# A change to a kernel

A Trainium2 kernel in raw Bass. Each change is traced through the code before it is run; then its result is given, and at the end why.

## The inputs

From the reference program:

~~~python
D_MODEL = 1024
BATCH = 1
SEQ = 512
DEPTH = 1
ATT_HEADS = 8
ATT_KV_HEADS = 2
ATT_GROUP = ATT_HEADS // ATT_KV_HEADS
HEAD_DIM = 64
WINDOW = 128
BLOCK = 128
ATT_Q = ATT_HEADS * HEAD_DIM
ATT_KV = ATT_KV_HEADS * HEAD_DIM
RWKV_HEADS = 8
RWKV_HEAD = 64
RWKV_DIM = RWKV_HEADS * RWKV_HEAD
DECAY_LORA = 64
ICLR_LORA = 64
GATE_LORA = 128
N_DIR = 2
GN_EPS = 64e-5
N_BRANCH = 2
N_EXPERTS = 16
EXPERT_FF = 2048
CAPACITY = 2
RMS_EPS = 1e-6
SHIFT_DIM = 3 * RWKV_DIM + N_DIR * DECAY_LORA + N_DIR * ICLR_LORA + GATE_LORA
GATE_DIM = N_BRANCH * D_MODEL
IN_DIM = ATT_Q + 2 * ATT_KV + SHIFT_DIM + GATE_DIM
IN_OFFSETS = (ATT_Q, ATT_Q + ATT_KV, ATT_Q + 2 * ATT_KV, ATT_Q + 2 * ATT_KV + SHIFT_DIM)
RWKV_OFFSETS = (RWKV_DIM, 2 * RWKV_DIM, 3 * RWKV_DIM,
                3 * RWKV_DIM + N_DIR * DECAY_LORA,
                3 * RWKV_DIM + N_DIR * (DECAY_LORA + ICLR_LORA))
kernel_name = "hybrid_swa_rwkv7_ecmoe_adaln"
F32 = jnp.float32
~~~

The reference program's inputs, by name, type and shape:

~~~text
x: float32 [1, 512, 1024]
c: float32 [1, 1024]
norm1_g: float32 [1, 1024]
norm2_g: float32 [1, 1024]
ada_w: float32 [1, 1024, 6144]
ada_b: float32 [1, 6144]
w_in: float32 [1, 1024, 4736]
attn_sink: float32 [1, 8]
shift_mu: float32 [1, 2, 1920]
decay_w0: float32 [1, 2, 512]
decay_w2: float32 [1, 2, 64, 512]
iclr_a0: float32 [1, 2, 512]
iclr_a2: float32 [1, 2, 64, 512]
gate_g2: float32 [1, 128, 512]
k_k: float32 [1, 512]
k_a: float32 [1, 512]
r_k: float32 [1, 8, 64]
lnx_g: float32 [1, 512]
lnx_b: float32 [1, 512]
w_br_attn: float32 [1, 512, 1024]
w_br_rwkv: float32 [1, 512, 1024]
w_out: float32 [1, 1024, 1024]
router_w: float32 [1, 1024, 16]
exp_w_gate: float32 [1, 16, 1024, 2048]
exp_w_up: float32 [1, 16, 1024, 2048]
exp_w_down: float32 [1, 16, 2048, 1024]
final_g: float32 [1024]
~~~

## The kernel

This version passes the check below. Parts that the changes do not touch are left out, as marked.

~~~python
from contextlib import ExitStack
import concourse.bass as bass
from concourse import mybir
P = 128
D, T = 1024, 512
KC = D // P
TT = T // P
HEADS, KV_HEADS, HD = 8, 2, 64
WINDOW = 128
RH, RN = 8, 64
CH = RH * RN
PAIRS = RH // 2
DIRS = 2
CHUNK = 64
STEPS = T // CHUNK
SUB = 16
LORA = 64
FEAT = 3 * CH + 2 * DIRS * LORA + 128
FB = FEAT // P
QB = HEADS * HD // P
RAWB = QB + 2 + FB
GATEB = 2 * D // P
GATE_COL = RAWB * P
NE, FF = 16, 2048
SLOTS = 2 * T // NE
EPAIRS = NE // 2
FBLK = FF // P
RING = 12
PER_PAIR = 2 * 24
GN_EPS, RMS_EPS = 64e-5, 1e-6
NEG = -1e30
KB = 256
ALU = mybir.AluOpType
ACT = mybir.ActivationFunctionType
AX = mybir.AxisListType
F32 = mybir.dt.float32
MU0, MU1, W0, A0, KKC, KAC, RKC, LG, LB, N1, CC = 0, 15, 30, 38, 46, 50, 54, 58, 62, 66, 74
NPAR = 82
class Signal:
    def __init__(self, sem):
        self.sem, self.n = sem, 0
    def step(self, eng, ins):
        self.n += 1
        ins.then_inc(self.sem, 1)
        eng.wait_ge(self.sem, self.n)
def hybrid_layer(nc, x, c, norm1_g, norm2_g, ada_w, ada_b, w_in, attn_sink, shift_mu, decay_w0,
# ... lines 47 to 49 left out
    with ctx:
        def sb(name, cols, rows=P):
            return ctx.enter_context(nc.sbuf_tensor(name, [rows, cols], F32))[:, :]
        sems = {}
        def sem(name):
            if name not in sems:
                sems[name] = ctx.enter_context(nc.semaphore(name))
            return sems[name]
        mod_rows = nc.dram_tensor("mod_rows", (32, P), F32, kind="Internal").ap()
        gate_pre = nc.dram_tensor("gate_pre", (GATEB * P, T), F32, kind="Internal").ap()
        rank_rows = nc.dram_tensor("rank_rows", (NE, T), F32, kind="Internal").ap()
        gate_rows = nc.dram_tensor("gate_rows", (NE, T), F32, kind="Internal").ap()
        arena = sb("arena", 196 * KB)
        def at(kb, cols):
            return arena[:, int(kb * KB):int(kb * KB) + cols]
        ident = sb("ident", P)
        head_ones = sb("head_ones", P)
# ... lines 67 to 78 left out
        pcol = sb("pcol", NPAR)
# ... lines 80 to 83 left out
        mu_rest = sb("mu_rest", FB)
        one_minus_ka = sb("one_minus_ka", PAIRS)
        sinks = sb("sinks", HEADS)
        stat = sb("stat", 48)
        att_stat = sb("att_stat", 6 * HEADS)
        Pc = sb("Pc", STEPS * DIRS * PAIRS)
        LW, A_, KD, LC, E_ = (at(o, 16 * KB) for o in (0, 16, 32, 48, 64))
        hT = at(80, 16 * KB)
        attT, GG, BON = at(96, 8 * KB), at(104, 8 * KB), at(112, 8 * KB)
        Vt, Rt, Kt, KKt = at(120, 8 * KB), at(128, 8 * KB), at(136, 8 * KB), at(144, 8 * KB)
        X0 = 152
        x_in = LW
        raw = at(80 - 2 * RAWB, RAWB * T)
        ada_ring = [at(120 + 8 * s, 8 * KB) for s in range(4)]
        ada_acc = at(X0, 24 * KB)
        w_grp = [at(16, 16 * KB), at(96, 16 * KB)]
        par_rows, adab_rows, mod_rows_sb = at(X0 + 24, P), at(X0 + 25, P), at(X0 + 26, P)
        wd_t, ad_t, gd_t = (at(X0 + 24 + 2 * n, T) for n in range(3))
        w2_sb, a2_sb, g2_sb = (at(X0 + 30 + 2 * n, T) for n in range(3))
        kpad = at(X0, 2 * T)
# ... lines 104 to 106 left out
        o_nat = at(X0 + 18, T)
        q_scaled = at(112, QB * T)
        w_gate_ring = [at(66, 8 * KB), at(172, 8 * KB), at(180, 8 * KB)]
        gate_stage = [at(74 + 2 * n, T) for n in range(3)]
        names = ["al_bd", "be_bd", "ka_bd", "v_bd", "be_nat", "ka_nat", "v_natp", "AkT", "Qs",
                 "D1", "D1T", "Fm", "Pt", "D2", "D2T"]
        place = {"al_bd": X0, "be_bd": X0 + 4, "ka_bd": X0 + 8, "v_bd": X0 + 12}
# ... lines 114 to 121 left out
        def four(ap):
            return ap.rearrange("p (d m t) -> p d m t", d=DIRS, m=PAIRS)
        def bd(ap):
            return ap.rearrange("p (d m t) -> p d m t", d=DIRS, m=PAIRS)
        def by(ap, n):
            return ap.rearrange("p (n t) -> p n t", n=n)
        gates = at(128, 32 * KB)
        wba, wbr = at(80, 16 * KB), at(64, 16 * KB)
        wo = at(0, 32 * KB)
        rwT = at(32, 8 * KB)
# ... lines 132 to 134 left out
        x2 = at(96, 16 * KB)
        h2 = at(112, 16 * KB)
        macc = at(128, 16 * KB)
        s2b, sh2b, gt1b, gt2b = (at(144 + 4 * n, D) for n in range(4))
        n2b = at(176, D)
        h2T = at(176, 16 * KB)
# ... lines 141 to 151 left out
        router_sb = at(140, KC * NE)
        top8 = sb("top8", 8, NE)
        rankT = sb("rankT", TT * NE)
        psum = ctx.enter_context(nc.psum_tensor("psum", [P, 8 * 512], F32))[:, :]
        def bank(b):
            return psum[:, b * 512:(b + 1) * 512]
        def gates_out(eng):
            for b in range(3):
                eng.wait_ge(sem(f"gate_out{b}"), 16 * len(range(b, GATEB, 3)))
        def mod_columns(pe, lo, hi):
            pe.wait_ge(sem("ada_used"), KC if hi <= 16 else 3 * KC)
            pe.wait_ge(sem("pcol_ready"), 2)
            for b in range(lo, hi):
                ins = nc.tensor.matmul(psum[:, 256 + b:257 + b], ada_acc[:, b * P:(b + 1) * P],
                                       ones_col[:, 0:1], start=True, stop=True)
            ins.then_inc(sem("mod_mm"), 1)
        def shifted(f):
            if f < 12:
                return by((Rt, Kt, Vt)[f // 4], 4)[:, f % 4, :]
            return (wd_t, ad_t, gd_t)[f - 12]
# ... lines 172 to 177 left out
        def scan_bank(name, d):
            return bank(2 * products[name] + d)
        def scan_made(eng, i, name, d):
            which, names = ("scan_copies", copies) if name in copies else ("scan_vecs", vecs)
            eng.wait_ge(sem(which), 2 * len(names) * i + 2 * names.index(name) + d + 1)
        def scan_product(eng, i, name, d):
            eng.wait_ge(sem("scan_mm"), 2 * len(p_names) * (i + 1) + 2 * p_names.index(name) + d + 1)
# ... lines 185 to 187 left out
        def _(sp):
# ... lines 189 to 203 left out
            def ada_piece(n):
                if n >= 4:
                    sp.wait_ge(sem("ada_used"), n - 3)
                load(ada_ring[n % 4], ada_w[0, (n % KC) * P:(n % KC + 1) * P,
                                            (n // KC) * 2048:(n // KC + 1) * 2048], f"ada_in{n % 4}")
# ... lines 209 to 226 left out
            sp.wait_ge(sem("mod_rows_ready"), 1)
            load(mod_rows, mod_rows_sb[0:32, :], "mod_rows_out")
            sp.wait_ge(sem("shift_done"), FB)
# ... lines 230 to 239 left out
                sp.wait_ge(sem("gate_raw"), idx + 1)
                load(gate_pre[idx * P:(idx + 1) * P, :], gate_stage[idx % 3], f"gate_out{idx % 3}")
            sp.wait_ge(sem("gate_mm"), GATEB)
            load(by(wba, 4), w_br_attn[0].rearrange("(k p) n -> p k n", p=P), "wbr_in")
            gates_out(sp)
            sp.wait_ge(sem("scan_done"), 1)
            load(by(gates, GATEB), gate_pre.rearrange("(g p) t -> p g t", p=P), "gates_in")
# ... lines 247 to 249 left out
            def expert_chunk(i, j):
                kind, k, e = j // 16, (j % 16) // 2, j % 2
                if kind < 2:
                    w = exp_w_up if kind else exp_w_gate
                    src = w[0, bass.ds(2 * i + e, 1), k * P:(k + 1) * P, :].rearrange("o p n -> p (o n)")
                    load(ring[j % RING], src, f"ring{j % RING}_in")
                else:
                    src = exp_w_down[0, bass.ds(2 * i + e, 1), 2 * k * P:(2 * k + 2) * P, :] \
                        .rearrange("o (b p) n -> p (o b) n", p=P)
                    load(by(ring[j % RING], 2), src, f"ring{j % RING}_in")
# ... lines 260 to 262 left out
            sp.wait_ge(sem("mod_rows_out"), 16)
# ... lines 264 to 276 left out
            sp.wait_ge(sem("h2_ready"), TT)
# ... lines 278 to 283 left out
            def pair_rows(i):
                for e in range(2):
                    for dst, src in ((rank_b, rank_rows), (gate_b, gate_rows)):
                        load(dst[e * SLOTS:(e + 1) * SLOTS, :],
                             src[bass.ds(2 * i + e, 1), :].partition_broadcast(SLOTS), "pair_rows_in")
# ... lines 289 to 308 left out
        def _(pool):
            order = Signal(sem("pool_order"))
            s = lambda ins: order.step(pool, ins)
            def select(o, i, pattern, base, cm, fill, op=ALU.is_ge):
                s(nc.gpsimd.affine_select(out=o, in_=i, compare_op=op, fill=fill, base=base,
                                          pattern=pattern, channel_multiplier=cm))
# ... lines 315 to 355 left out
            for h in range(2):
                s(nc.gpsimd.iota(slot_col[h * 64:(h + 1) * 64, :], [[0, 1]], base=0, channel_multiplier=1,
                                 allow_small_or_imprecise_dtypes=True))
            pool.wait_ge(sem("dist_abs"), 1)
            select(neg_dist, neg_dist, [[1, 3 * P]], 0, -1, NEG)
            select(neg_dist, neg_dist, [[-1, 3 * P]], 2 * P, 1, NEG)
            pool.sem_inc(sem("consts_ready"), 1)
            pool.wait_ge(sem("prep_done"), 1)
            halves = half_sel.unsqueeze(1).unsqueeze(3).broadcast_to([P, PAIRS, 2, CHUNK])
            token = lambda i, d: bass.ds(pool.snap(i * CHUNK if d == 0 else (STEPS - 1) * CHUNK - i * CHUNK), CHUNK)
            ar = alrho.rearrange("p (d m w t) -> p d m w t", d=DIRS, m=PAIRS, w=2)
            with pool.Fori(0, STEPS) as i:
                toks = [token(i, d) for d in range(DIRS)]
                def spread(n, one, d):
                    return nc.gpsimd.tensor_tensor(
                        bd(tile[n])[:, d].rearrange("p m (h t) -> p m h t", h=2),
                        one.unsqueeze(2).broadcast_to([P, PAIRS, 2, CHUNK]), halves, ALU.mult)
# ... lines 373 to 386 left out
        def _(pe):
# ... lines 388 to 398 left out
                    pe.wait_ge(sem("proj_bank_free"), 1)
# ... lines 400 to 403 left out
            def project(dst_sem, grp, lhs, idx, mod8, free):
                pe.wait_ge(sem("proj_bank_free"), free)
                for k in range(KC):
                    ins = mm(bank(mod8), lhs(k), by(hT, KC)[:, k, :], start=(k == 0), stop=(k == KC - 1))
                ins.then_inc(sem(dst_sem), 1)
            def plain(g, j):
                return lambda k: by(w_grp[g], KC)[:, k, j * P:(j + 1) * P]
            pe.wait_ge(sem("proj_bank_free"), KC)
# ... lines 412 to 422 left out
            pe.wait_ge(sem("proj_bank_free"), KC + RAWB)
            mod_columns(pe, 16, 48)
            pe.wait_ge(sem("modT_ready"), 2)
            nc.tensor.transpose(bank(1)[0:32, 0:P], modT[:, 16:48], ident).then_inc(sem("modR"), 1)
# ... lines 427 to 444 left out
            pe.wait_ge(sem("mod_rows_ready"), 1)
# ... lines 446 to 448 left out
            pe.wait_ge(sem("kpad_ready"), 3)
# ... lines 450 to 472 left out
                def transpose_probs(h):
                    n = q * HEADS + h
                    pe.wait_ge(sem("probs_ready"), n + 1)
                    if n >= 2:
                        pe.wait_ge(sem("pT_ready"), n - 1)
                    for j in range(hi - lo):
                        ins = nc.tensor.transpose(bank(4 + n % 2)[:, j * P:(j + 1) * P],
                                                  p_all.rearrange("p (h t) -> p h t", h=HEADS)[:, h, j * P:(j + 1) * P], ident)
                    ins.then_inc(sem("pT_mm"), 1)
# ... lines 482 to 502 left out
            pe.wait_ge(sem("attT_ready"), TT)
            pe.wait_ge(sem("kk_sq"), 1)
            for m in range(PAIRS):
                mm(bank(m), head_ones, by(E_[:, 0:8 * KB], PAIRS)[:, m, :], start=True, stop=True) \
                    .then_inc(sem("kk_mm"), 1)
            pe.wait_ge(sem("bonus_in"), 1)
            for m in range(PAIRS):
                mm(bank(4 + m), head_ones, by(E_[:, 8 * KB:16 * KB], PAIRS)[:, m, :], start=True, stop=True) \
                    .then_inc(sem("bonus_mm"), 1)
            B = {n: bd(t) for n, t in tile.items()}
            S_bd = bd(state)
            ar = alrho.rearrange("p (d m x) -> p d m x", d=DIRS, m=PAIRS)
            Q = tile["Qs"].rearrange("p (d w m t) -> p w d m t", w=2, d=DIRS, m=PAIRS)
            pe.sem_inc(sem("scan_mm"), 2 * len(p_names))
            with pe.Fori(0, STEPS) as i:
                def product(name, waits, terms, width=P, signal=True, first=True, last=True):
                    for d in range(DIRS):
                        for w in waits:
# ... lines 521 to 531 left out
                def transposed(name, waits, src):
                    for d in range(DIRS):
                        for w in waits:
                            scan_made(pe, i, w, d) if w != "state_ready" else pe.wait_ge(sem(w), 2 * i + d + 1)
                        for m in range(PAIRS):
                            ins = nc.tensor.transpose(scan_bank(name, d)[:, m * P:(m + 1) * P],
                                                      B[src][:, d, m, :], ident)
                        ins.then_inc(sem("scan_mm"), 1)
                def t_(n):
                    return lambda d, m: B[n][:, d, m, :]
# ... lines 542 to 574 left out
            for m in range(PAIRS):
                mm(bank(4 + m), head_ones, by(yT[:, 8 * KB:16 * KB], PAIRS)[:, m, :], start=True, stop=True) \
                    .then_inc(sem("gn_var_mm"), 1)
            pe.wait_ge(sem("wbr_in"), 32)
            pe.wait_ge(sem("rwT_ready"), 1)
            pe.wait_ge(sem("gn_centred"), 1)
            pe.wait_ge(sem("gn_vare"), PAIRS)
            for m in range(KC):
                if m >= 4:
                    pe.wait_ge(sem("mixT_ready"), m - 3)
                for n, (w, src) in enumerate(((wba, attT), (wbr, rwT))):
                    for k in range(4):
                        ins = mm(bank(2 * (m % 4) + n), by(w, 4)[:, k, m * P:(m + 1) * P],
                                 by(src, 4)[:, k, :], start=(k == 0), stop=(k == 3))
                ins.then_inc(sem("mix_mm"), 1)
            pe.wait_ge(sem("wo_in"), 16)
            pe.wait_ge(sem("mixT_ready"), KC)
            for t in range(TT):
                for n in range(2):
                    for k in range(KC):
                        ins = mm(bank(2 * t + n), by(mixT, KC)[:, k, t * P:(t + 1) * P],
                                 by(wo, KC)[:, k, n * 512:(n + 1) * 512], start=(k == 0), stop=(k == KC - 1))
                ins.then_inc(sem("out_mm"), 1)
            pe.wait_ge(sem("h2_ready"), TT)
            for k in range(KC):
                if k >= 4:
                    pe.wait_ge(sem("h2T_ready"), k - 3)
                for t in range(TT):
                    ins = nc.tensor.transpose(bank(k % 4)[:, t * P:(t + 1) * P],
                                              by(h2, TT)[:, t, k * P:(k + 1) * P], ident)
                ins.then_inc(sem("h2T_mm"), 1)
            pe.wait_ge(sem("h2T_ready"), KC)
            pe.wait_ge(sem("rows_in"), 80)
            for t in range(TT):
                for k in range(KC):
                    ins = mm(bank(4 + t)[:, 0:NE], by(h2T, KC)[:, k, t * P:(t + 1) * P],
                             by(router_sb, KC)[:, k, :], start=(k == 0), stop=(k == KC - 1))
            ins.then_inc(sem("router_mm"), 1)
            pe.wait_ge(sem("aff_ready"), 1)
            for t in range(TT):
                ins = nc.tensor.transpose(bank(0)[0:NE, t * P:(t + 1) * P], by(aff, TT)[:, t, :], ident)
# ... lines 616 to 666 left out
        def _(act):
# ... lines 668 to 683 left out
            for idx in range(4):
                act.wait_ge(sem("proj_mm"), idx + 1)
                fn(rawb[:, idx, :], bank(idx), ACT.Copy).then_inc(sem("proj_bank_free"), 1)
            with act.Fori(0, 2) as it:
                for j in range(8):
                    act.wait_ge(sem("proj_mm"), 8 * it + 4 + j + 1)
                    fn(raw[:, bass.ds(8 * T * it + (4 + j) * T, T)], bank((4 + j) % 8), ACT.Copy) \
                        .then_inc(sem("proj_bank_free"), 1)
            act.wait_ge(sem("proj_mm"), 21)
            fn(rawb[:, 20, :], bank(4), ACT.Copy).then_inc(sem("proj_bank_free"), 1)
            act.wait_ge(sem("ada_used"), 3 * KC)
            act.wait_ge(sem("mu_ready"), 1)
            act.wait_ge(sem("mod_rows_out"), 16)
            act.wait_ge(sem("proj_bank_free"), KC + RAWB)
            for f in range(FB):
                fn(shifted(f), rawb[:, QB + 2 + f, :], ACT.Copy, scale=mu_rest[:, f:f + 1]) \
                    .then_inc(sem("shift_0"), 1)
            act.wait_ge(sem("shift_done"), FB)
            fn(wd_t, wd_t, ACT.Tanh).then_inc(sem("lora_x"), 1)
            fn(gd_t, gd_t, ACT.Sigmoid).then_inc(sem("lora_x"), 1)
# ... lines 704 to 719 left out
            def gate_out(idx):
                act.wait_ge(sem("gate_mm"), idx + 1)
                if idx >= 3:
                    act.wait_ge(sem(f"gate_out{idx % 3}"), 16 * (idx // 3))
                fn(gate_stage[idx % 3], bank(2 + idx % 2), ACT.Copy).then_inc(sem("gate_raw"), 1)
            act.wait_ge(sem("lora_mm"), 20)
            for q in range(TT):
# ... lines 727 to 737 left out
                fn(by(attT, 4)[:, :, q * P:(q + 1) * P], by(bank(7), 4), ACT.Copy) \
                    .then_inc(sem("attT_ready"), 1)
            act.wait_ge(sem("kk_raw"), 1)
            gates_out(act)
            fn(E_[:, 0:8 * KB], KKt, ACT.Square).then_inc(sem("kk_sq"), 1)
            for m in range(PAIRS):
                act.wait_ge(sem("kk_mm"), m + 1)
                fn(by(E_[:, 0:8 * KB], PAIRS)[:, m, :], bank(m), ACT.Sqrt).then_inc(sem("kk_norm"), 1)
            act.wait_ge(sem("bonus_mm"), 4)
            act.wait_ge(sem("kk_done"), 1)
            fn(E_, LC, ACT.Exp).then_inc(sem("exp_lc"), 1)
            fn(LW, LW, ACT.Exp).then_inc(sem("exp_lcw"), 1)
            act.wait_ge(sem("exp_lc"), 1)
            fn(LC, LC, ACT.Exp, scale=-1.0).then_inc(sem("exp_neg"), 1)
            act.sem_inc(sem("y_free"), 2)
            yv = four(yT)
            B = {n: bd(t) for n, t in tile.items()}
            with act.Fori(0, STEPS) as i:
                def copy_out(name, dst):
                    for d in range(DIRS):
                        scan_product(act, i, name, d)
                        fn(B[dst][:, d], by(scan_bank(name, d), PAIRS), ACT.Copy).then_inc(sem("scan_copies"), 1)
# ... lines 760 to 770 left out
                for d in range(DIRS):
                    tok = bass.ds(i * CHUNK if d == 0 else (STEPS - 1) * CHUNK - i * CHUNK, CHUNK)
                    scan_product(act, i, "Y", d)
                    fn(yv[:, d, :, tok], by(scan_bank("Y", d)[:, 0:PAIRS * CHUNK], PAIRS), ACT.Copy) \
                        .then_inc(sem("y_free"), 1)
            act.wait_ge(sem("gn_centred"), 1)
            fn(yT[:, 8 * KB:16 * KB], yT[:, 0:8 * KB], ACT.Square).then_inc(sem("gn_sq"), 1)
            act.wait_ge(sem("gn_vare"), 4)
            fn(gn_tmp, gn_tmp, ACT.Sqrt).then_inc(sem("gn_std"), 1)
            act.wait_ge(sem("gates_in"), 16)
            for n in range(4):
                g = gates[:, n * 2048:(n + 1) * 2048]
                fn(g, g, ACT.Sigmoid).then_inc(sem("gate_ready"), 1)
            for t in range(TT):
                act.wait_ge(sem("x2_ready"), t + 1)
                fn(at(180, D), by(x2, TT)[:, t, :], ACT.Square, accum_out=stat[:, 8 + t:9 + t]) \
                    .then_inc(sem("x2_sq"), 1)
                act.wait_ge(sem("x2_sq"), t + 1)
            act.wait_ge(sem("x2_ms"), 1)
            fn(stat[:, 16:20], stat[:, 12:16], ACT.Sqrt).then_inc(sem("x2_rms"), 1)
            act.wait_ge(sem("h2_ready"), TT)
            for k in range(KC):
                act.wait_ge(sem("h2T_mm"), k + 1)
                fn(by(h2T, KC)[:, k, :], bank(k % 4), ACT.Copy).then_inc(sem("h2T_ready"), 1)
            act.wait_ge(sem("lg_ready"), 1)
            fn(affs, affs, ACT.Exp).then_inc(sem("aff_exp"), 1)
            act.wait_ge(sem("affT_mm"), 1)
            fn(affT, bank(0)[0:NE, :], ACT.Copy).then_inc(sem("affT_ready"), 1)
            with act.Fori(0, EPAIRS) as i:
                for g in range(2):
                    act.wait_ge(sem("xe_mm"), 2 * i + g + 1)
                    fn(xeT[:, g * 512:(g + 1) * 512], bank(g), ACT.Copy).then_inc(sem("xe_ready"), 1)
                act.wait_ge(sem("ring_used"), PER_PAIR * i + 16)
                for n in range(4):
# ... lines 805 to 818 left out
        def _(dve):
# ... lines 820 to 822 left out
            dve.wait_ge(sem("params_T"), 2)
            v.tensor_copy(pcol, psum[:, 0:NPAR]).then_inc(sem("pcol_ready"), 1)
            v.tensor_copy(adab, psum[:, 128:176]).then_inc(sem("pcol_ready"), 1)
            dve.wait_ge(sem("pcol_ready"), 2)
            s(v.tensor_tensor(mu_rest, pcol[:, MU0:MU0 + FB], pcol[:, MU1:MU1 + FB], ALU.add))
            v.tensor_scalar(mu_rest, mu_rest, -1.0, 1.0, ALU.mult, ALU.add).then_inc(sem("mu_ready"), 1)
            s(v.tensor_scalar(one_minus_ka, pcol[:, KAC:KAC + 4], -1.0, 1.0, ALU.mult, ALU.add))
            dve.wait_ge(sem("sig_c"), 1)
            s(v.tensor_tensor(cond, pcol[:, CC:CC + KC], stat[:, 0:KC], ALU.mult))
# ... lines 832 to 835 left out
            def ada(n):
                dve.wait_ge(sem(f"ada_in{n % 4}"), 16 * (n // 4 + 1))
                k, part = n % KC, ada_acc[:, (n // KC) * 2048:(n // KC + 1) * 2048]
                if k == 0:
                    ins = v.tensor_scalar(part, ada_ring[n % 4], cond[:, 0:1], None, ALU.mult)
                else:
                    dve.wait_ge(sem("ada_used"), n)
                    ins = v.scalar_tensor_tensor(part, ada_ring[n % 4], cond[:, k:k + 1], part, ALU.mult, ALU.add)
                ins.then_inc(sem("ada_used"), 1)
            def rstd(src, ms_sem, rms_sem, base):
                v.tensor_scalar(stat[:, base + 4:base + 8], stat[:, base:base + 4], 1.0 / D, RMS_EPS,
                                ALU.mult, ALU.add).then_inc(sem(ms_sem), 1)
                dve.wait_ge(sem(rms_sem), 1)
                return v.reciprocal(stat[:, base + 12:base + 16], stat[:, base + 8:base + 12])
# ... lines 850 to 855 left out
            dve.wait_ge(sem("mod_mm"), 1)
# ... lines 857 to 860 left out
            for k in range(KC):
                dve.wait_ge(sem("xT"), k + 1)
                v.tensor_scalar(by(hT, KC)[:, k, :], bank(k % 7 + 1), s1[:, k:k + 1], modT[:, k:k + 1],
                                ALU.mult, ALU.add).then_inc(sem("proj_bank_free"), 1)
            for n in range(KC, 3 * KC):
                ada(n)
            dve.sem_inc(sem("w2_free"), 1)
            dve.wait_ge(sem("mod_mm"), 2)
            v.tensor_tensor(modT[:, 16:48], psum[:, 272:304], adab[:, 16:48], ALU.add) \
                .then_inc(sem("modT_ready"), 1)
            dve.wait_ge(sem("modR"), 1)
            v.tensor_copy(mod_rows_sb[0:32, :], bank(1)[0:32, 0:P]).then_inc(sem("mod_rows_ready"), 1)
            rawb = by(raw, RAWB)
            for f in [12, 13, 14] + list(range(12)):
                dve.wait_ge(sem("shift_0"), FB)
                p = rawb[:, QB + 2 + f, :]
                o = shifted(f)
                s(v.scalar_tensor_tensor(o[:, 1:T], p[:, 0:T - 1], pcol[:, MU0 + f:MU0 + f + 1], o[:, 1:T],
                                         ALU.mult, ALU.add))
                v.scalar_tensor_tensor(o[:, 0:T - 1], p[:, 1:T], pcol[:, MU1 + f:MU1 + f + 1], o[:, 0:T - 1],
                                       ALU.mult, ALU.add).then_inc(sem("shift_done"), 1)
            dve.wait_ge(sem("mod_mm"), 2)
            q_all = raw[:, 0:QB * T]
            v.tensor_scalar(q_scaled, q_all, HD ** -0.5, None, ALU.mult).then_inc(sem("kpad_ready"), 1)
            dve.wait_ge(sem("consts_ready"), 1)
            for h in range(2):
                ins = v.tensor_scalar(by(kpad, 2)[:, h, :], rawb[:, QB, :], half_sel[:, h:h + 1], None, ALU.mult)
            ins.then_inc(sem("kpad_ready"), 1)
            dve.wait_ge(sem("vT"), 1)
            v.tensor_copy(v_nat, bank(7)).then_inc(sem("kpad_ready"), 1)
# ... lines 891 to 947 left out
                    .then_inc(sem("o_ready"), 1)
            dve.wait_ge(sem("attT_mm"), TT)
            dve.sem_inc(sem("kk_raw"), 1)
            gates_out(dve)
            bon = E_[:, 8 * KB:16 * KB]
            s(v.tensor_tensor(bon, KD[:, 0:2048], KD[:, 2048:4096], ALU.add))
            for m in range(PAIRS):
                s(v.scalar_tensor_tensor(by(bon, 4)[:, m, :], by(Rt, 4)[:, m, :], pcol[:, RKC + m:RKC + m + 1],
                                         by(bon, 4)[:, m, :], ALU.mult, ALU.mult))
            dve.sem_inc(sem("bonus_in"), 1)
            dve.wait_ge(sem("kk_norm"), 4)
            nrm = E_[:, 0:8 * KB]
            s(v.tensor_scalar(nrm, nrm, 1e-12, None, ALU.max))
            s(v.reciprocal(nrm, nrm))
            s(v.tensor_tensor(KKt, KKt, nrm, ALU.mult))
            for m in range(PAIRS):
                dve.wait_ge(sem("bonus_mm"), m + 1)
                s(v.tensor_tensor(by(BON, 4)[:, m, :], bank(4 + m), by(Vt, 4)[:, m, :], ALU.mult))
            dve.sem_inc(sem("kk_done"), 1)
            for d in range(DIRS):
                h = slice(d * 2048, (d + 1) * 2048)
                s(v.tensor_tensor(A_[:, h], A_[:, h], KKt, ALU.mult))
            dve.wait_ge(sem("exp_lc"), 1)
            pcv = Pc.rearrange("p (s d m) -> p d m s", s=STEPS, d=DIRS)
            e5 = E_.rearrange("p (d m s t) -> p d m s t", d=DIRS, m=PAIRS, s=STEPS)
            s(v.tensor_copy(pcv[:, 0], e5[:, 0, :, :, CHUNK - 1]))
            for st in range(STEPS):
                s(v.tensor_copy(pcv[:, 1, :, st], e5[:, 1, :, STEPS - 1 - st, 0]))
            for d in range(DIRS):
                h = slice(d * 2048, (d + 1) * 2048)
                s(v.tensor_tensor(E_[:, h], E_[:, h], Rt, ALU.mult))
            dve.wait_ge(sem("exp_lcw"), 1)
            for d in range(DIRS):
                h = slice(d * 2048, (d + 1) * 2048)
                s(v.scalar_tensor_tensor(LW[:, h], LW[:, h], -1.0, KKt, ALU.mult, ALU.mult))
            dve.wait_ge(sem("exp_neg"), 1)
            s(v.tensor_tensor(A_, A_, LC, ALU.mult))
            s(v.tensor_tensor(KD, KD, LC, ALU.mult))
            dve.sem_inc(sem("prep_done"), 1)
            B = {n: bd(t) for n, t in tile.items()}
            S_bd = bd(state)
            s(v.memset(state, 0.0))
            dve.sem_inc(sem("state_ready"), 2)
            Q = tile["Qs"].rearrange("p (d w m t) -> p w d m t", w=2, d=DIRS, m=PAIRS)
            with dve.Fori(0, STEPS) as i:
                def masked(name, dst, mask):
                    for d in range(DIRS):
                        scan_product(dve, i, name, d)
                        v.tensor_tensor(B[dst][:, d], by(scan_bank(name, d), PAIRS),
                                        mask[:, d * P:(d + 1) * P].unsqueeze(1).broadcast_to([P, PAIRS, P]),
                                        ALU.mult).then_inc(sem("scan_vecs"), 1)
                def masked_halves(name, dst, mask):
                    for d in range(DIRS):
                        scan_product(dve, i, name, d)
                        v.tensor_tensor(B[dst][:, d].rearrange("p m (h t) -> p m h t", h=2),
                                        by(scan_bank(name, d), PAIRS)[:, :, 0:CHUNK].unsqueeze(2)
                                        .broadcast_to([P, PAIRS, 2, CHUNK]),
                                        by(mask[:, d * P:(d + 1) * P], 2).unsqueeze(1)
                                        .broadcast_to([P, PAIRS, 2, CHUNK]),
                                        ALU.mult).then_inc(sem("scan_vecs"), 1)
                def masked_rho(name, w):
                    for d in range(DIRS):
                        scan_product(dve, i, name, d)
                        v.tensor_tensor(Q[:, w, d], by(scan_bank(name, d), PAIRS)[:, :, CHUNK:2 * CHUNK],
                                        mask_QT[:, d * 64:(d + 1) * 64].unsqueeze(1)
                                        .broadcast_to([P, PAIRS, CHUNK]),
                                        ALU.mult).then_inc(sem("scan_vecs"), 1)
                def plus(name, dst, add):
                    for d in range(DIRS):
                        scan_product(dve, i, name, d)
                        v.tensor_tensor(B[dst][:, d], by(scan_bank(name, d), PAIRS), B[add][:, d], ALU.add) \
                            .then_inc(sem("scan_vecs"), 1)
# ... lines 1020 to 1056 left out
            dve.sem_inc(sem("gn_centred"), 1)
# ... lines 1058 to 1060 left out
                    .then_inc(sem("gn_vare"), 1)
# ... lines 1062 to 1068 left out
            s(v.tensor_tensor(rwT, rwT, BON, ALU.add))
            v.tensor_tensor(rwT, rwT, GG, ALU.mult).then_inc(sem("rwT_ready"), 1)
            tmp = [at(40, T), at(42, T)]
            gv = by(gates, GATEB)
            dve.wait_ge(sem("gate_ready"), 4)
            for m in range(KC):
                dve.wait_ge(sem("mix_mm"), m + 1)
                if m:
                    dve.wait_ge(sem("mixT_ready"), m)
                s(v.tensor_tensor(tmp[0], gv[:, m, :], bank(2 * (m % 4)), ALU.mult))
                s(v.tensor_tensor(tmp[1], gv[:, KC + m, :], bank(2 * (m % 4) + 1), ALU.mult))
                v.tensor_tensor(by(mixT, KC)[:, m, :], tmp[0], tmp[1], ALU.add).then_inc(sem("mixT_ready"), 1)
            dve.wait_ge(sem("rows_in"), 80)
            t1 = at(128, D)
            for t in range(TT):
                dve.wait_ge(sem("out_mm"), t + 1)
                if t:
                    dve.wait_ge(sem("x2_ready"), t)
                s(v.tensor_tensor(t1, psum[:, 1024 * t:1024 * t + 1024], gt1b, ALU.mult))
                v.tensor_tensor(by(x2, TT)[:, t, :], by(x2, TT)[:, t, :], t1, ALU.add) \
                    .then_inc(sem("x2_ready"), 1)
            dve.wait_ge(sem("n2_in"), 16)
            s(v.scalar_tensor_tensor(s2b, s2b, 1.0, n2b, ALU.add, ALU.mult))
            dve.wait_ge(sem("x2_sq"), TT)
            s(rstd(None, "x2_ms", "x2_rms", 8))
            for t in range(TT):
                s(v.scalar_tensor_tensor(by(h2, TT)[:, t, :], by(x2, TT)[:, t, :], stat[:, 20 + t:21 + t], s2b,
                                         ALU.mult, ALU.mult))
                v.tensor_tensor(by(h2, TT)[:, t, :], by(h2, TT)[:, t, :], sh2b, ALU.add) \
                    .then_inc(sem("h2_ready"), 1)
            dve.wait_ge(sem("router_mm"), 1)
            lg = psum[:, 2048:4096].rearrange("p (t n) -> p t n", t=TT)[:, :, 0:NE]
            mx = stat[:, 40:44]
            s(v.tensor_reduce(mx, lg, AX.X, ALU.max))
            v.tensor_tensor(by(affs, TT), lg, mx.unsqueeze(2).broadcast_to([P, TT, NE]), ALU.subtract) \
# ... lines 1104 to 1161 left out
_INS = ["x", "c", "norm1_g", "norm2_g", "ada_w", "ada_b", "w_in", "attn_sink", "shift_mu", "decay_w0",
        "decay_w2", "iclr_a0", "iclr_a2", "gate_g2", "k_k", "k_a", "r_k", "lnx_g", "lnx_b", "w_br_attn",
        "w_br_rwkv", "w_out", "router_w", "exp_w_gate", "exp_w_up", "exp_w_down", "final_g"]
def kernel(**inputs):
# ... lines 1166 to 1171 left out
    for name in _INS:
        a = _np.ascontiguousarray(inputs[name])
        arrays[f"in_{name}_dram"] = a
        args.append(nc.dram_tensor(f"in_{name}_dram", a.shape, _mybir.dt.from_np(a.dtype), kind="ExternalInput").ap())
    args.append(nc.dram_tensor("out_dram", (1, T, D), F32, kind="ExternalOutput").ap())
# ... lines 1177 to 1180 left out
~~~

## The check

Each version is built for the chip and then run in the instruction-level simulator with its race detector on. The run must end, and the outputs must be finite and agree with the reference within bounds. A version can fail by a data race, a semaphore race, a deadlock, NaN or inf, wrong values, a read of memory that it has not written, or a refusal by the build. The simulator fills memory that was never written with NaN and refuses most reads of bytes that still belong to an earlier tile.

## Change 1, to the kernel above

~~~diff
--- before.py
+++ after.py
@@ -97,7 +97,7 @@
         ada_ring = [at(120 + 8 * s, 8 * KB) for s in range(4)]
         ada_acc = at(X0, 24 * KB)
         w_grp = [at(16, 16 * KB), at(96, 16 * KB)]
-        par_rows, adab_rows, mod_rows_sb = at(X0 + 24, P), at(X0 + 25, P), at(X0 + 26, P)
+        par_rows, adab_rows, mod_rows_sb = at(X0 + 24, P), at(X0 + 25, P), at(118, P)
         wd_t, ad_t, gd_t = (at(X0 + 24 + 2 * n, T) for n in range(3))
         w2_sb, a2_sb, g2_sb = (at(X0 + 30 + 2 * n, T) for n in range(3))
         kpad = at(X0, 2 * T)
@@ -107,6 +107,7 @@
         o_nat = at(X0 + 18, T)
         q_scaled = at(112, QB * T)
         w_gate_ring = [at(66, 8 * KB), at(172, 8 * KB), at(180, 8 * KB)]
+        head_rk = at(X0 + 18, PAIRS * P)
         gate_stage = [at(74 + 2 * n, T) for n in range(3)]
         names = ["al_bd", "be_bd", "ka_bd", "v_bd", "be_nat", "ka_nat", "v_natp", "AkT", "Qs",
                  "D1", "D1T", "Fm", "Pt", "D2", "D2T"]
@@ -360,6 +361,18 @@
             select(neg_dist, neg_dist, [[1, 3 * P]], 0, -1, NEG)
             select(neg_dist, neg_dist, [[-1, 3 * P]], 2 * P, 1, NEG)
             pool.sem_inc(sem("consts_ready"), 1)
+            pool.wait_ge(sem("kk_raw"), 1)
+            bon = at(X0 + 8, 8 * KB)
+            s(nc.gpsimd.tensor_tensor(bon, KD[:, 0:2048], KD[:, 2048:4096], ALU.add))
+            s(nc.gpsimd.tensor_tensor(bon, bon, Rt, ALU.mult))
+            pool.sem_inc(sem("bonus_in"), 1)
+            pool.wait_ge(sem("exp_lc"), 1)
+            pool.wait_ge(sem("Pc_ready"), 1)
+            for d in range(DIRS):
+                h = slice(d * 2048, (d + 1) * 2048)
+                s(nc.gpsimd.tensor_tensor(E_[:, h], E_[:, h], Rt, ALU.mult))
+            pool.wait_ge(sem("exp_neg"), 1)
+            s(nc.gpsimd.tensor_tensor(KD, KD, LC, ALU.mult))
             pool.wait_ge(sem("prep_done"), 1)
             halves = half_sel.unsqueeze(1).unsqueeze(3).broadcast_to([P, PAIRS, 2, CHUNK])
             token = lambda i, d: bass.ds(pool.snap(i * CHUNK if d == 0 else (STEPS - 1) * CHUNK - i * CHUNK), CHUNK)
@@ -503,11 +516,11 @@
             pe.wait_ge(sem("attT_ready"), TT)
             pe.wait_ge(sem("kk_sq"), 1)
             for m in range(PAIRS):
-                mm(bank(m), head_ones, by(E_[:, 0:8 * KB], PAIRS)[:, m, :], start=True, stop=True) \
+                mm(bank(m), head_ones, by(at(X0, 8 * KB), PAIRS)[:, m, :], start=True, stop=True) \
                     .then_inc(sem("kk_mm"), 1)
-            pe.wait_ge(sem("bonus_in"), 1)
+            pe.wait_ge(sem("bonus_in"), 2)
             for m in range(PAIRS):
-                mm(bank(4 + m), head_ones, by(E_[:, 8 * KB:16 * KB], PAIRS)[:, m, :], start=True, stop=True) \
+                mm(bank(4 + m), head_rk[:, m * P:(m + 1) * P], by(at(X0 + 8, 8 * KB), PAIRS)[:, m, :], start=True, stop=True) \
                     .then_inc(sem("bonus_mm"), 1)
             B = {n: bd(t) for n, t in tile.items()}
             S_bd = bd(state)
@@ -575,41 +588,56 @@
             for m in range(PAIRS):
                 mm(bank(4 + m), head_ones, by(yT[:, 8 * KB:16 * KB], PAIRS)[:, m, :], start=True, stop=True) \
                     .then_inc(sem("gn_var_mm"), 1)
+            def branch(w, src, b, m):
+                for k in range(4):
+                    ins = mm(bank(b), by(w, 4)[:, k, m * P:(m + 1) * P], by(src, 4)[:, k, :],
+                             start=(k == 0), stop=(k == 3))
+                return ins
+            pe.wait_ge(sem("gn_centred"), 1)
+            pe.wait_ge(sem("wbr_in"), 16)
+            for m in range(4):
+                branch(wba, attT, m, m)
             pe.wait_ge(sem("wbr_in"), 32)
+            pe.wait_ge(sem("gn_vare"), PAIRS)
             pe.wait_ge(sem("rwT_ready"), 1)
-            pe.wait_ge(sem("gn_centred"), 1)
-            pe.wait_ge(sem("gn_vare"), PAIRS)
             for m in range(KC):
                 if m >= 4:
                     pe.wait_ge(sem("mixT_ready"), m - 3)
-                for n, (w, src) in enumerate(((wba, attT), (wbr, rwT))):
-                    for k in range(4):
-                        ins = mm(bank(2 * (m % 4) + n), by(w, 4)[:, k, m * P:(m + 1) * P],
-                                 by(src, 4)[:, k, :], start=(k == 0), stop=(k == 3))
-                ins.then_inc(sem("mix_mm"), 1)
+                    branch(wba, attT, m % 4, m)
+                branch(wbr, rwT, 4 + m % 4, m).then_inc(sem("mix_mm"), 1)
             pe.wait_ge(sem("wo_in"), 16)
             pe.wait_ge(sem("mixT_ready"), KC)
-            for t in range(TT):
+            def out_proj(t):
                 for n in range(2):
                     for k in range(KC):
                         ins = mm(bank(2 * t + n), by(mixT, KC)[:, k, t * P:(t + 1) * P],
                                  by(wo, KC)[:, k, n * 512:(n + 1) * 512], start=(k == 0), stop=(k == KC - 1))
                 ins.then_inc(sem("out_mm"), 1)
-            pe.wait_ge(sem("h2_ready"), TT)
-            for k in range(KC):
-                if k >= 4:
-                    pe.wait_ge(sem("h2T_ready"), k - 3)
-                for t in range(TT):
-                    ins = nc.tensor.transpose(bank(k % 4)[:, t * P:(t + 1) * P],
+            def h2_transposed(t):
+                pe.wait_ge(sem("h2_ready"), t + 1)
+                for k in range(KC):
+                    ins = nc.tensor.transpose(bank(2 * t + k // 4)[:, (k % 4) * P:(k % 4 + 1) * P],
                                               by(h2, TT)[:, t, k * P:(k + 1) * P], ident)
                 ins.then_inc(sem("h2T_mm"), 1)
-            pe.wait_ge(sem("h2T_ready"), KC)
+            def router(t):
+                pe.wait_ge(sem("h2T_ready"), t + 1)
+                for k in range(KC):
+                    ins = mm(bank(2 * t)[:, 0:NE], by(h2T, KC)[:, k, t * P:(t + 1) * P],
+                             by(router_sb, KC)[:, k, :], start=(k == 0), stop=(k == KC - 1))
+                ins.then_inc(sem("router_mm"), 1)
+            out_proj(0)
+            out_proj(1)
             pe.wait_ge(sem("rows_in"), 80)
-            for t in range(TT):
-                for k in range(KC):
-                    ins = mm(bank(4 + t)[:, 0:NE], by(h2T, KC)[:, k, t * P:(t + 1) * P],
-                             by(router_sb, KC)[:, k, :], start=(k == 0), stop=(k == KC - 1))
-            ins.then_inc(sem("router_mm"), 1)
+            h2_transposed(0)
+            out_proj(2)
+            router(0)
+            h2_transposed(1)
+            out_proj(3)
+            router(1)
+            h2_transposed(2)
+            router(2)
+            h2_transposed(3)
+            router(3)
             pe.wait_ge(sem("aff_ready"), 1)
             for t in range(TT):
                 ins = nc.tensor.transpose(bank(0)[0:NE, t * P:(t + 1) * P], by(aff, TT)[:, t, :], ident)
@@ -691,13 +719,6 @@
                         .then_inc(sem("proj_bank_free"), 1)
             act.wait_ge(sem("proj_mm"), 21)
             fn(rawb[:, 20, :], bank(4), ACT.Copy).then_inc(sem("proj_bank_free"), 1)
-            act.wait_ge(sem("ada_used"), 3 * KC)
-            act.wait_ge(sem("mu_ready"), 1)
-            act.wait_ge(sem("mod_rows_out"), 16)
-            act.wait_ge(sem("proj_bank_free"), KC + RAWB)
-            for f in range(FB):
-                fn(shifted(f), rawb[:, QB + 2 + f, :], ACT.Copy, scale=mu_rest[:, f:f + 1]) \
-                    .then_inc(sem("shift_0"), 1)
             act.wait_ge(sem("shift_done"), FB)
             fn(wd_t, wd_t, ACT.Tanh).then_inc(sem("lora_x"), 1)
             fn(gd_t, gd_t, ACT.Sigmoid).then_inc(sem("lora_x"), 1)
@@ -738,13 +759,11 @@
                 fn(by(attT, 4)[:, :, q * P:(q + 1) * P], by(bank(7), 4), ACT.Copy) \
                     .then_inc(sem("attT_ready"), 1)
             act.wait_ge(sem("kk_raw"), 1)
-            gates_out(act)
-            fn(E_[:, 0:8 * KB], KKt, ACT.Square).then_inc(sem("kk_sq"), 1)
+            fn(at(X0, 8 * KB), KKt, ACT.Square).then_inc(sem("kk_sq"), 1)
             for m in range(PAIRS):
                 act.wait_ge(sem("kk_mm"), m + 1)
-                fn(by(E_[:, 0:8 * KB], PAIRS)[:, m, :], bank(m), ACT.Sqrt).then_inc(sem("kk_norm"), 1)
-            act.wait_ge(sem("bonus_mm"), 4)
-            act.wait_ge(sem("kk_done"), 1)
+                fn(by(at(X0, 8 * KB), PAIRS)[:, m, :], bank(m), ACT.Sqrt).then_inc(sem("kk_norm"), 1)
+            gates_out(act)
             fn(E_, LC, ACT.Exp).then_inc(sem("exp_lc"), 1)
             fn(LW, LW, ACT.Exp).then_inc(sem("exp_lcw"), 1)
             act.wait_ge(sem("exp_lc"), 1)
@@ -781,17 +800,21 @@
             for n in range(4):
                 g = gates[:, n * 2048:(n + 1) * 2048]
                 fn(g, g, ACT.Sigmoid).then_inc(sem("gate_ready"), 1)
+            def h2_out(t):
+                act.wait_ge(sem("h2T_mm"), t + 1)
+                fn(by(h2T, KC)[:, :, t * P:(t + 1) * P], by(psum[:, 1024 * t:1024 * (t + 1)], KC), ACT.Copy) \
+                    .then_inc(sem("h2T_ready"), 1)
             for t in range(TT):
                 act.wait_ge(sem("x2_ready"), t + 1)
-                fn(at(180, D), by(x2, TT)[:, t, :], ACT.Square, accum_out=stat[:, 8 + t:9 + t]) \
+                if t:
+                    act.wait_ge(sem("x2_sq"), t)
+                fn(at(132, D), by(x2, TT)[:, t, :], ACT.Square, accum_out=stat[:, 8 + t:9 + t]) \
                     .then_inc(sem("x2_sq"), 1)
-                act.wait_ge(sem("x2_sq"), t + 1)
-            act.wait_ge(sem("x2_ms"), 1)
-            fn(stat[:, 16:20], stat[:, 12:16], ACT.Sqrt).then_inc(sem("x2_rms"), 1)
-            act.wait_ge(sem("h2_ready"), TT)
-            for k in range(KC):
-                act.wait_ge(sem("h2T_mm"), k + 1)
-                fn(by(h2T, KC)[:, k, :], bank(k % 4), ACT.Copy).then_inc(sem("h2T_ready"), 1)
+                act.wait_ge(sem("x2_ms"), t + 1)
+                fn(stat[:, 16 + t:17 + t], stat[:, 12 + t:13 + t], ACT.Sqrt).then_inc(sem("x2_rms"), 1)
+                if t:
+                    h2_out(t - 1)
+            h2_out(TT - 1)
             act.wait_ge(sem("lg_ready"), 1)
             fn(affs, affs, ACT.Exp).then_inc(sem("aff_exp"), 1)
             act.wait_ge(sem("affT_mm"), 1)
@@ -825,7 +848,7 @@
             v.tensor_copy(adab, psum[:, 128:176]).then_inc(sem("pcol_ready"), 1)
             dve.wait_ge(sem("pcol_ready"), 2)
             s(v.tensor_tensor(mu_rest, pcol[:, MU0:MU0 + FB], pcol[:, MU1:MU1 + FB], ALU.add))
-            v.tensor_scalar(mu_rest, mu_rest, -1.0, 1.0, ALU.mult, ALU.add).then_inc(sem("mu_ready"), 1)
+            s(v.tensor_scalar(mu_rest, mu_rest, -1.0, 1.0, ALU.mult, ALU.add))
             s(v.tensor_scalar(one_minus_ka, pcol[:, KAC:KAC + 4], -1.0, 1.0, ALU.mult, ALU.add))
             dve.wait_ge(sem("sig_c"), 1)
             s(v.tensor_tensor(cond, pcol[:, CC:CC + KC], stat[:, 0:KC], ALU.mult))
@@ -865,20 +888,22 @@
             for n in range(KC, 3 * KC):
                 ada(n)
             dve.sem_inc(sem("w2_free"), 1)
+            dve.wait_ge(sem("ada_used"), 3 * KC)
+            rawb = by(raw, RAWB)
+            for f in range(FB):
+                dve.wait_ge(sem("proj_bank_free"), KC + QB + 2 + f + 1)
+                p = rawb[:, QB + 2 + f, :]
+                o = shifted(f)
+                s(v.tensor_scalar(o, p, mu_rest[:, f:f + 1], None, ALU.mult))
+                s(v.scalar_tensor_tensor(o[:, 1:T], p[:, 0:T - 1], pcol[:, MU0 + f:MU0 + f + 1], o[:, 1:T],
+                                         ALU.mult, ALU.add))
+                v.scalar_tensor_tensor(o[:, 0:T - 1], p[:, 1:T], pcol[:, MU1 + f:MU1 + f + 1], o[:, 0:T - 1],
+                                       ALU.mult, ALU.add).then_inc(sem("shift_done"), 1)
             dve.wait_ge(sem("mod_mm"), 2)
             v.tensor_tensor(modT[:, 16:48], psum[:, 272:304], adab[:, 16:48], ALU.add) \
                 .then_inc(sem("modT_ready"), 1)
             dve.wait_ge(sem("modR"), 1)
             v.tensor_copy(mod_rows_sb[0:32, :], bank(1)[0:32, 0:P]).then_inc(sem("mod_rows_ready"), 1)
-            rawb = by(raw, RAWB)
-            for f in [12, 13, 14] + list(range(12)):
-                dve.wait_ge(sem("shift_0"), FB)
-                p = rawb[:, QB + 2 + f, :]
-                o = shifted(f)
-                s(v.scalar_tensor_tensor(o[:, 1:T], p[:, 0:T - 1], pcol[:, MU0 + f:MU0 + f + 1], o[:, 1:T],
-                                         ALU.mult, ALU.add))
-                v.scalar_tensor_tensor(o[:, 0:T - 1], p[:, 1:T], pcol[:, MU1 + f:MU1 + f + 1], o[:, 0:T - 1],
-                                       ALU.mult, ALU.add).then_inc(sem("shift_done"), 1)
             dve.wait_ge(sem("mod_mm"), 2)
             q_all = raw[:, 0:QB * T]
             v.tensor_scalar(q_scaled, q_all, HD ** -0.5, None, ALU.mult).then_inc(sem("kpad_ready"), 1)
@@ -948,41 +973,34 @@
                     .then_inc(sem("o_ready"), 1)
             dve.wait_ge(sem("attT_mm"), TT)
             dve.sem_inc(sem("kk_raw"), 1)
-            gates_out(dve)
-            bon = E_[:, 8 * KB:16 * KB]
-            s(v.tensor_tensor(bon, KD[:, 0:2048], KD[:, 2048:4096], ALU.add))
             for m in range(PAIRS):
-                s(v.scalar_tensor_tensor(by(bon, 4)[:, m, :], by(Rt, 4)[:, m, :], pcol[:, RKC + m:RKC + m + 1],
-                                         by(bon, 4)[:, m, :], ALU.mult, ALU.mult))
+                s(v.tensor_scalar(head_rk[:, m * P:(m + 1) * P], head_ones, pcol[:, RKC + m:RKC + m + 1], None,
+                                  ALU.mult))
             dve.sem_inc(sem("bonus_in"), 1)
             dve.wait_ge(sem("kk_norm"), 4)
-            nrm = E_[:, 0:8 * KB]
+            nrm = at(X0, 8 * KB)
             s(v.tensor_scalar(nrm, nrm, 1e-12, None, ALU.max))
             s(v.reciprocal(nrm, nrm))
             s(v.tensor_tensor(KKt, KKt, nrm, ALU.mult))
-            for m in range(PAIRS):
-                dve.wait_ge(sem("bonus_mm"), m + 1)
-                s(v.tensor_tensor(by(BON, 4)[:, m, :], bank(4 + m), by(Vt, 4)[:, m, :], ALU.mult))
-            dve.sem_inc(sem("kk_done"), 1)
-            for d in range(DIRS):
-                h = slice(d * 2048, (d + 1) * 2048)
-                s(v.tensor_tensor(A_[:, h], A_[:, h], KKt, ALU.mult))
             dve.wait_ge(sem("exp_lc"), 1)
             pcv = Pc.rearrange("p (s d m) -> p d m s", s=STEPS, d=DIRS)
             e5 = E_.rearrange("p (d m s t) -> p d m s t", d=DIRS, m=PAIRS, s=STEPS)
             s(v.tensor_copy(pcv[:, 0], e5[:, 0, :, :, CHUNK - 1]))
             for st in range(STEPS):
                 s(v.tensor_copy(pcv[:, 1, :, st], e5[:, 1, :, STEPS - 1 - st, 0]))
+            dve.sem_inc(sem("Pc_ready"), 1)
             for d in range(DIRS):
                 h = slice(d * 2048, (d + 1) * 2048)
-                s(v.tensor_tensor(E_[:, h], E_[:, h], Rt, ALU.mult))
+                s(v.tensor_tensor(A_[:, h], A_[:, h], KKt, ALU.mult))
             dve.wait_ge(sem("exp_lcw"), 1)
             for d in range(DIRS):
                 h = slice(d * 2048, (d + 1) * 2048)
                 s(v.scalar_tensor_tensor(LW[:, h], LW[:, h], -1.0, KKt, ALU.mult, ALU.mult))
             dve.wait_ge(sem("exp_neg"), 1)
             s(v.tensor_tensor(A_, A_, LC, ALU.mult))
-            s(v.tensor_tensor(KD, KD, LC, ALU.mult))
+            for m in range(PAIRS):
+                dve.wait_ge(sem("bonus_mm"), m + 1)
+                s(v.tensor_tensor(by(BON, 4)[:, m, :], bank(4 + m), by(Vt, 4)[:, m, :], ALU.mult))
             dve.sem_inc(sem("prep_done"), 1)
             B = {n: bd(t) for n, t in tile.items()}
             S_bd = bd(state)
@@ -1075,11 +1093,13 @@
                 dve.wait_ge(sem("mix_mm"), m + 1)
                 if m:
                     dve.wait_ge(sem("mixT_ready"), m)
-                s(v.tensor_tensor(tmp[0], gv[:, m, :], bank(2 * (m % 4)), ALU.mult))
-                s(v.tensor_tensor(tmp[1], gv[:, KC + m, :], bank(2 * (m % 4) + 1), ALU.mult))
+                s(v.tensor_tensor(tmp[0], gv[:, m, :], bank(m % 4), ALU.mult))
+                s(v.tensor_tensor(tmp[1], gv[:, KC + m, :], bank(4 + m % 4), ALU.mult))
                 v.tensor_tensor(by(mixT, KC)[:, m, :], tmp[0], tmp[1], ALU.add).then_inc(sem("mixT_ready"), 1)
             dve.wait_ge(sem("rows_in"), 80)
             t1 = at(128, D)
+            dve.wait_ge(sem("n2_in"), 16)
+            s(v.scalar_tensor_tensor(s2b, s2b, 1.0, n2b, ALU.add, ALU.mult))
             for t in range(TT):
                 dve.wait_ge(sem("out_mm"), t + 1)
                 if t:
@@ -1087,17 +1107,17 @@
                 s(v.tensor_tensor(t1, psum[:, 1024 * t:1024 * t + 1024], gt1b, ALU.mult))
                 v.tensor_tensor(by(x2, TT)[:, t, :], by(x2, TT)[:, t, :], t1, ALU.add) \
                     .then_inc(sem("x2_ready"), 1)
-            dve.wait_ge(sem("n2_in"), 16)
-            s(v.scalar_tensor_tensor(s2b, s2b, 1.0, n2b, ALU.add, ALU.mult))
-            dve.wait_ge(sem("x2_sq"), TT)
-            s(rstd(None, "x2_ms", "x2_rms", 8))
-            for t in range(TT):
+                dve.wait_ge(sem("x2_sq"), t + 1)
+                v.tensor_scalar(stat[:, 12 + t:13 + t], stat[:, 8 + t:9 + t], 1.0 / D, RMS_EPS,
+                                ALU.mult, ALU.add).then_inc(sem("x2_ms"), 1)
+                dve.wait_ge(sem("x2_rms"), t + 1)
+                s(v.reciprocal(stat[:, 20 + t:21 + t], stat[:, 16 + t:17 + t]))
                 s(v.scalar_tensor_tensor(by(h2, TT)[:, t, :], by(x2, TT)[:, t, :], stat[:, 20 + t:21 + t], s2b,
                                          ALU.mult, ALU.mult))
                 v.tensor_tensor(by(h2, TT)[:, t, :], by(h2, TT)[:, t, :], sh2b, ALU.add) \
                     .then_inc(sem("h2_ready"), 1)
-            dve.wait_ge(sem("router_mm"), 1)
-            lg = psum[:, 2048:4096].rearrange("p (t n) -> p t n", t=TT)[:, :, 0:NE]
+            dve.wait_ge(sem("router_mm"), TT)
+            lg = psum.rearrange("p (t n) -> p t n", t=TT)[:, :, 0:NE]
             mx = stat[:, 40:44]
             s(v.tensor_reduce(mx, lg, AX.X, ALU.max))
             v.tensor_tensor(by(affs, TT), lg, mx.unsqueeze(2).broadcast_to([P, TT, NE]), ALU.subtract) \
~~~

### Trace

1. The diff, hunk by hunk.
 - `mod_rows_sb` moves from `at(X0 + 26, P)` to `at(118, P)`.
 - New name `head_rk = at(X0 + 18, PAIRS * P)`.
 - Pool gains the `bon` sum and product, the `E_`×`Rt` and the `KD`×`LC` products; semaphores `kk_raw`, `bonus_in`, `exp_lc`, `Pc_ready`, `exp_neg`.
 - PE reads the squares at `X0` and `bon` at `X0 + 8`; `bonus_in` is now awaited at 2.
 - PE `branch`: attention products for m = 0..3 start at `wbr_in` 16, into banks 0-3; the rwkv products use banks 4-7.
 - PE output projection, `h2` transposes and router run per token tile, in banks 2t and 2t+1.
 - ACT loses its 15 shift copies with the waits `ada_used`, `mu_ready`, `mod_rows_out` and `proj_bank_free`; its Square and Sqrt move to `X0`; `gates_out(act)` moves later; the waits on `bonus_mm` and `kk_done` go.
 - ACT norm section runs per tile, with scratch at `at(132, D)` and a new `h2_out`.
 - DVE: `mu_rest` is waited locally; the shift loop moves ahead of `modT`; `shift_0` goes.
 - DVE bonus section shrinks and `Pc_ready` is new; the mix reads banks m%4 and 4+m%4; the norm goes per tile; the logits are read from banks 0, 2, 4, 6.

2. The new bytes of `mod_rows_sb`. `at(kb, cols)` starts at column kb×256, so `at(118, P)` is columns 30208..30335. `q_scaled = at(112, QB * T)` starts at 28672 and has 4×512 = 2048 columns, so it ends at 30719. The staging rows lie inside `q_scaled`. The other printed neighbours are clear: `w_grp[1]` ends at KB 112, `ada_ring` begins at 120, and `raw` runs from 80−42 = 38 to 80.

3. Why the old address was safe. It was KB 178, which is `ad_t`. ACT issued `act.wait_ge(sem("mod_rows_out"), 16)` before the first shift copy, and DVE then waited `shift_0` for 15 before anything later, `q_scaled` included. So every DVE write after the shift came after the mod_rows transfer had landed. Both links, `mod_rows_out` on ACT and `shift_0` on DVE, are removed.

4. Is the `q_scaled` write still ordered after the transfer that reads `mod_rows_sb`? The sequences:
 - DVE: `dve.wait_ge(sem("modR"), 1)`, then `v.tensor_copy(mod_rows_sb[0:32, :], ...)` incrementing `mod_rows_ready`, then `dve.wait_ge(sem("mod_mm"), 2)`, then `v.tensor_scalar(q_scaled, q_all, ...)`.
 - SP: `sp.wait_ge(sem("mod_rows_ready"), 1)`, then `load(mod_rows, mod_rows_sb[0:32, :], "mod_rows_out")`.
 `mod_mm` was already 2: the earlier `mod_mm` wait before `modT` needed the same value. So that second wait holds nothing. No line in this contiguous stretch of DVE code waits on `mod_rows_out`. The next transfer on SP starts only when `mod_rows_ready` is seen, while DVE goes straight to `q_scaled`.

5. Do the access footprints really meet? The transfer reads partitions 0..31, columns 30208..30335. The `q_scaled` instruction writes all 128 partitions, columns 28672..30719. Yes. The Trainium skill's DMA page gives a completion semaphore as the only sign that a transfer is done, with roughly 2 µs of fixed cost per transfer; a 2048-column fp32 DVE operation takes about as long or less, so the overwrite can come while the rows are still being read. Nothing orders the two: this is a read-write race between DMA and DVE on every schedule. There is also a DVE-after-DVE overwrite of these bytes with no wait on `mod_rows_ready`; the DMA pair is enough.

6. Shift loop on DVE. `dve.wait_ge(sem("proj_bank_free"), KC + QB + 2 + f + 1)`: f = 0 needs 15, i.e. 8 from DVE and 7 ACT copies, and block 6 is the seventh; f = 14 needs 29 = 8+21. Targets `Vt`, `Rt`, `Kt` cover ada_ring slots 0-2, and `ada_used` 24 precedes. `wd_t` and the rest begin at 176, just past `ada_acc` (152..176). `par_rows` at 176 was read before `params_T`. Closed.

7. `bonus_in`. Pool and DVE each add 1 and PE waits for 2, the full sum, so neither can stand in for the other. Closed. `head_rk` at KB 170..172 takes the bytes of `o_nat`, and DVE's `attT_mm` wait of TT comes before its writes. `bon` sits at 160..168, written after `kk_raw`, which follows the same wait.

8. `E_` (64..80) overlays the gate ring and `gate_stage` (74..80). Its first writer is now ACT's Exp after `gates_out(act)`; Pool multiplies it after `exp_lc` and `Pc_ready`, and DVE reads it for `Pc` in between. ACT's in-place Exp of `LC` waits `exp_lc`, and the multiplications by `LC` wait `exp_neg`. Pool's loop begins after `prep_done`, which DVE signals after `bonus_mm` 4, so the reads of `bon` and `nrm` are over before `al_bd` and its neighbours replace them. Closed on the printed lines; part of the Pool loop is left out.

9. `wbr_in` at 16 while a second transfer shares that semaphore (the total awaited is 32). The DMA page warns that two transfers in flight on one semaphore can meet an intermediate count together. The `wba` load is issued after `gate_mm`; the second load itself lies in omitted lines, so whether the first is known complete before it is issued cannot be read. A possible second fault, and much later.

10. Norm tail. For t = 0: out_proj(0) into banks 0-1, DVE reads them, `h2_ready` 1, transposes back into banks 0-1, ACT `h2_out(0)`, then the router into bank 0 after `h2T_ready` 1. Last trip t = 3 uses banks 6-7 likewise. `n2b` (176..180) shares bytes with `h2T` but is read before the tile loop and hence before `h2_ready`. Scratch 132..136 is clear of `t1` (128..132) and `router_sb` (140). `h2_out(t-1)` on ACT follows the Sqrt of tile t, and PE issues out_proj(t) before it needs `h2T_ready` t for router(t-1); no cycle. The logit view with stride 1024 matches banks 2t. Closed.

11. Weighing. The race of steps 2-5 is fixed by printed lines, comes early in the run, and is on every schedule unordered; the `wbr_in` count is later and depends on unseen lines. The forecast is a data race between the `mod_rows` transfer reading `mod_rows_sb` and the DVE write of `q_scaled`.

Verdict before the run: it fails with a data race (chance of passing: 4 in 100).

### Result

The version failed with a data race.

~~~text
RaceCondition: Single-core race (core 0)
WRITE(arena) without proper synchronization with prior op WRITE(arena) which is DVE instruction #93, but this WRITE is only synchronized with DVE instructions through #92.
Prior Instruction I-3400 : DVE TensorCopy wait:S[modR]>=1 out=[dt.float32@arena_set+30208:[[50176, 32], [1, 128]]] in=[dt.float32@psum_set+512:[[4096, 32], [1, 128]]]  update:S[mod_rows_ready]++1
Current Instruction I-3402 : DVE TensorScalarPtr wait:S[mod_mm]>=2 out=[dt.float32@arena_set+28672:[[50176, 128], [1, 2048]]] in=[dt.float32@arena_set+9728:[[50176, 128], [1, 2048]], 0.125] op0=AluOpType.mult reverse0=False op1=AluOpType.bypass reverse1=False apply_transpose=False is_tensor_scalar_addr=False is_scalar_tensor_tensor=False is_tensor_tensor_scan=False negate_second_output=False  update:S[kpad_ready]++1
~~~

## Trying a fix

Steps 2 to 5 found this fault. I-3400 is the copy into `mod_rows_sb` at 30208, and I-3402 writes `q_scaled` from 28672. The message reports the DVE write pair, synchronized only through #92. Waiting for `mod_rows_out` closes both pairs. Step 9's `wbr_in` count is likely open too, so SP gets a wait.

~~~diff
--- before.py
+++ after.py
@@ -245,4 +245,5 @@
             gates_out(sp)
             sp.wait_ge(sem("scan_done"), 1)
+            sp.wait_ge(sem("wbr_in"), 16)
             load(by(gates, GATEB), gate_pre.rearrange("(g p) t -> p g t", p=P), "gates_in")
             load(by(wbr, 4), w_br_rwkv[0].rearrange("(k p) n -> p k n", p=P), "wbr_in")
@@ -906,4 +907,5 @@
             v.tensor_copy(mod_rows_sb[0:32, :], bank(1)[0:32, 0:P]).then_inc(sem("mod_rows_ready"), 1)
             dve.wait_ge(sem("mod_mm"), 2)
+            dve.wait_ge(sem("mod_rows_out"), 16)
             q_all = raw[:, 0:QB * T]
             v.tensor_scalar(q_scaled, q_all, HD ** -0.5, None, ALU.mult).then_inc(sem("kpad_ready"), 1)
~~~

The transfer starts after `mod_rows_ready` and ends with `mod_rows_out` at 16, so the new DVE wait orders `q_scaled` after both the copy and the transfer's read. SP needs nothing later from DVE to issue it, so no cycle appears. The `wba` load is already issued when SP waits for 16, and a second `wbr_in` load after that point cannot fill PE's count. The remaining risk is a later race in the bonus, scan or norm sections, partly in unseen lines. Chance of passing: 72 in 100.

The patched version passed the check.

The run confirms the repair in the simulator; no chip ran the patched version. The wait on `mod_rows_out` cures the fault, since 16 comes only after the copy and the transfer's read. It gives up overlap of that transfer with the `q_scaled` write. The SP wait on `wbr_in` answers step 9. The context lines of the patch show that SP waited only for the `gate_out` counts and `scan_done` between the two `wbr_in` loads, and no printed line makes either follow the landing of `wba`. Unless left-out lines do so, parts of both loads could fill the count of 16 on PE. No run tested this wait alone, so its need is not proven.

## Why change 1 failed

The message shows the rule: on DVE an overlapping write needs a wait that covers the earlier one, or an explicit drain between them, even though both are on one engine. Before the change the rows lay at KB 178, outside `q_scaled`, and the chain `mod_rows_ready`, `mod_rows_out`, ACT, `shift_0` held DVE back.

A chip could be harmed too (not run): SP's `load(mod_rows, ...)` reads these rows after `mod_rows_ready`, and the Trainium skill's DMA page makes the completion semaphore the ordering that a kernel has.

The trace in hindsight. The forecast of a data race on these bytes was right, though step 11 named the DMA read against `q_scaled` and the message names the two DVE writes. Steps 4 and 5 decided it: they found the overlap and the empty wait, and step 5 also stated the reported pair.

Step 2 is false in "The other printed neighbours are clear": `BON` at KB 112, 8 KB long, and `h2` at 112, 16 KB long, also cover KB 118, though they are written later.

Step 9 rested on left-out lines. Its doubt about the failing version stays open: that run stopped earlier, and the patched version already carries SP's wait on `wbr_in`. Step 8 also leaned partly on the left-out Pool loop.

To carry over. When a change moves a staging buffer and also removes waits, list every buffer that covers the new address and check that its next writer waits, by a semaphore path, both for the staging write and for the DMA that reads it.
